# A change to a kernel

A Trainium2 kernel in raw Bass. Each change is traced through the code before it is run; then its result is given, and at the end why.

## The inputs

From the reference program:

~~~python
D_MODEL = 1024
BATCH = 1
SEQ = 512
DEPTH = 1
D_MIX = D_MODEL
N_GROUPS = 4
GROUP_W = D_MIX // N_GROUPS
A_HEADS = 4
A_QK_DIM = GROUP_W // A_HEADS // 2
A_V_DIM = 2 * A_QK_DIM
B_HEADS = 4
B_HEAD_DIM = GROUP_W // B_HEADS
MOBA_BLOCK = 256
MOBA_TOPK = 3
C_HEADS = 4
C_V_DIM = GROUP_W // C_HEADS
C_K_DIM = C_V_DIM // 2
GLA_RANK = 16
GLA_TAU = 16.0
GLA_CHUNK = 64
D_WIDTH = GROUP_W
D_BLOCKS = 4
D_BLOCK_DIM = D_WIDTH // D_BLOCKS
CONV_W = 4
LRU_C = 8.0
N_EXPERTS = 32
TOP_K = 4
D_FF = D_MODEL
SWIGLU_ALPHA = 1.702
SWIGLU_LIMIT = 7.0
MOE_BLOCK = 128
Q_BLOCK = 128
EPS = 1e-6
A_Q = A_HEADS * 2 * A_QK_DIM
A_K = A_HEADS * 2 * A_QK_DIM
A_V = A_HEADS * A_V_DIM
B_Q = GROUP_W
B_K = GROUP_W
B_V = GROUP_W
C_Q = C_HEADS * C_K_DIM
C_K = C_HEADS * C_K_DIM
C_V = C_HEADS * C_V_DIM
C_G = GLA_RANK
C_R = C_HEADS * C_V_DIM
D_X = D_WIDTH
D_G = D_WIDTH
D_IN = A_Q + A_K + A_V + B_Q + B_K + B_V + C_Q + C_K + C_V + C_G + C_R + D_X + D_G
DEPTH_2 = 2
NSA_HEADS = 8
N_SELECT = 16
def setup_inputs(seed=0):
    out = dict(first_inputs(seed))
    for name, value in second_inputs(seed + 1).items():
        if name != "x":
            out[name + "_2"] = value
    return out
def setup_inputs(seed=0):
    import zlib
    import numpy as np
    out = dict(_drawn_inputs(seed))
    spreads = {}
    factors = {'a_q_gain': 6.613,
     'a_k_gain': 6.739,
     'a_lam_q1': 2.844,
     'a_lam_k1': 4.531,
     'a_lam_q2': 200.0,
     'b_q_gain': 8.0,
     'b_k_gain': 8.0,
     'c_b_g': 6.244,
     'c_out_gain': 6.771,
     'd_b_a': 8.0,
     'd_b_x': 8.0,
     'router_b': 4.732,
     'exp_b_up': 8.0,
     'exp_b_down': 8.0,
     'cmp_pos_k_2': 7.894,
     'mla_q_norm_2': 8.0,
     'mla_kv_norm_2': 3.315,
     'nsa_out_norm_2': 4.198,
     'mla_out_norm_2': 4.234,
     'mlp_norm_2': 2.885}
    for name, (base, spread) in spreads.items():
        noise = np.random.default_rng([zlib.crc32(name.encode()), seed]).standard_normal(out[name].shape)
        drawn = base * np.exp(spread * noise) if base else spread * noise
        out[name] = __import__('jax').numpy.asarray(drawn.astype(out[name].dtype))
    for name, factor in factors.items():
        out[name] = (out[name] * factor).astype(out[name].dtype)
    return out
~~~

## The kernel

This version passes the check below. Parts that the changes do not touch are left out, as marked.

~~~python
import math
from contextlib import ExitStack, contextmanager
import numpy as np
import concourse.bass as bass
from concourse import mybir
F32 = mybir.dt.float32
BF16 = mybir.dt.bfloat16
F32R = mybir.dt.float32r
I32 = mybir.dt.int32
U32 = mybir.dt.uint32
ALU = mybir.AluOpType
ACT = mybir.ActivationFunctionType
X = mybir.AxisListType.X
P = 128
S = 512
NT = S // P
D = 1024
ND = D // P
EPS = 1e-6
NEG = -1e30
COL = 512
SLOTS = 3
SLOT = ND * COL
# ... lines 24 to 33 left out
NE, TOPK, FF = 32, 4, 1024
BR = 32
PARTS = P // BR
# ... lines 37 to 41 left out
YCOLS = D // PARTS
# ... lines 43 to 64 left out
        self.engine, self.sem, self.n = engine, sem, 0
# ... lines 66 to 131 left out
FIRST_MOD = 2 * D // COL
NARROW = 256
IN1 = [(c, c + NARROW) for c in range(0, 2048, NARROW)] + [(2048, 2176), (2176, 2320), (2320, 2576), (2576, 2832)]
IN2 = [(1024, 1536), (1536, 1720), (0, 512), (512, 1024)]
def chunk_view(k, key):
    n = k.chunk_no[key]
    base = (n % SLOTS) * SLOT
    _, parts = k.plan[n]
    return [k.ring[:, base + off:base + off + size].rearrange("p (k n) -> p k n", n=width)
            for off, size, _, width in parts]
def wait_chunk(k, eng, key):
    n = k.chunk_no[key]
    eng.wait_ge(k.ring_loaded[n % SLOTS], k.loaded_at[n])
def load_chunks(k, sp, last_key):
    limit = k.chunk_no[last_key] + SLOTS if last_key is not None else SLOTS - 1
    while k.next_load <= min(limit, k.load_end):
# ... lines 148 to 150 left out
        base = (n % SLOTS) * SLOT
# ... lines 152 to 160 left out
def split_chunk(k, key):
    (w,) = chunk_view(k, key)
    if key not in k.split_no:
# ... lines 164 to 170 stand in the diff
        k.last_group[k.chunk_no[job.chunk]] = first + n + 1
    k.n_groups += len(jobs)
    chunks = list(dict.fromkeys(job.chunk for job in jobs))
    opening_job = {job.chunk: n for n, job in reversed(list(enumerate(jobs)))}
    order = {e: [n for n, j in enumerate(jobs) if j.eng == e] for e in ("act", "dve")}
    rank = {n: i for e in order for i, n in enumerate(order[e])}
    finish_rank = {n: i for i, n in enumerate(n for n, j in enumerate(jobs) if j.finish)}
    with ExitStack() as ctx:
        evac_done = {e: nc.alloc_semaphore(f"{name}_{e}_evacuated") for e in order}
        evac_step = {e: nc.alloc_semaphore(f"{name}_{e}_step") for e in order}
        hi_made, lo_made = nc.alloc_semaphore(f"{name}_hi_made"), nc.alloc_semaphore(f"{name}_lo_made")
        finished = nc.alloc_semaphore(f"{name}_finished")
        bank = [ctx.enter_context(nc.psum_tensor(f"{name}_bank{i}", [P, COL], F32)) for i in range(banks)]
        turn_bank = [ctx.enter_context(nc.psum_tensor(f"{name}_turn{i}", [P, COL], F32)) for i in range(turns)]
        opening = NormTurn(k, f"{name}_norm", norm, k.hT, ctx, bank + turn_bank, room) if norm is not None else ready
        behind = tails(ctx, bank, turn_bank, evac_done, rank) if tails else []
        if opening is None and behind and behind[0].first is None:
            opening = behind[0]
        aside = beside and beside(ctx, evac_done)
        block = ctx.enter_context(nc.Block())
        for tail in behind:
# ... lines 192 to 195 left out
        def pieces(c):
            blocks = chunk_view(k, chunks[c])[0].shape[1]
# ... lines 198 to 207 left out
        def _(pe):
# ... lines 209 to 221 left out
            def in_halves(first, tail):
                half = S // 2
                for h in range(2):
                    tail.wait_tiles(pe, h * NT // 2 + NT // 2)
                    for n, job in enumerate(jobs[first:first + NT], first):
                        if h == 0 and n == first + 2:
                            tail.turn(pe, NT - 1)
                        if h == 0 and n >= banks:
                            pe.wait_ge(evac_done[jobs[n - banks].eng], rank[n - banks] + 1)
# ... lines 231 to 243 left out
            for n, job in enumerate(jobs):
# ... lines 245 to 248 left out
                if halved is not None and halved <= n < halved + NT:
                    if n == halved:
                        in_halves(n, behind[0])
                    continue
                if n >= banks:
                    e = jobs[n - banks].eng
                    pe.wait_ge(evac_done[e], rank[n - banks] + 1)
                opens = n == opening_job[job.chunk]
                starts = {at.start: piece for piece, at in pieces(chunks.index(job.chunk))} if opens else {}
                out = bank[n % banks][:job.m, :job.n]
                for i, (lhsT, rhs) in enumerate(job.mm):
                    if opening and n == 0:
                        opening.wait_block(pe, i)
                    if inner:
                        inner(behind, pe, n, i)
# ... lines 264 to 273 left out
                mm.then_inc(k.groups_done, 1)
            for tail in behind:
                tail.tensor_end(pe)
        def work(eng, e, split):
# ... lines 278 to 284 stand in the diff
            if opening:
                opening.scalar_halves(eng) if e == "act" else opening.vector_halves(eng)
            for n, job in enumerate(jobs):
                for tail in behind:
# ... lines 289 to 293 left out
                if job.eng == e:
# ... lines 295 to 299 left out
                    job.evac(e, chain, bank[n % banks][:job.m, :job.n]).then_inc(evac_done[e], 1)
# ... lines 301 to 305 left out
                for tail in behind:
# ... lines 307 to 325 left out
        def _(dve):
            def split(c):
                (w,), halves = chunk_view(k, chunks[c]), split_chunk(k, chunks[c])
                for piece, at in pieces(c):
                    dve.wait_ge(hi_made, piece + 1)
                    if gain is None:
                        lo = nc.vector.tensor_tensor(halves.lo[:, at], w[:, at], halves.hi[:, at].bitcast(F32), ALU.subtract)
                    else:
                        for j in range(at.start, at.stop):
                            lo = nc.vector.scalar_tensor_tensor(halves.lo[:, j], w[:, j], gain[:, j:j + 1], halves.hi[:, j].bitcast(F32), ALU.mult, ALU.subtract)
                    lo.then_inc(lo_made, 1)
            work(dve, "dve", split)
def copy_to(k, dst, scale=None, bias=None):
# ... lines 339 to 356 left out
def split_transpose_stage(k, name, blocks, ready):
    nc = k.nc
    with ExitStack() as ctx:
        turned, hi_made, lo_made = (nc.alloc_semaphore(f"{name}_{s}") for s in ("turned", "hi_made", "lo_made"))
# ... lines 361 to 370 left out
        def _(act):
            for n, (src, dst, factor) in enumerate(sources):
                if n >= len(ready):
                    act.wait_ge(turned, n - len(ready) + 1)
                nc.scalar.activation(dst.hi, src, ACT.Copy, scale=factor).then_inc(hi_made, 1)
        @block.vector
        def _(dve):
            for n, (src, dst, factor) in enumerate(sources):
                dve.wait_ge(hi_made, n + 1)
                nc.vector.scalar_tensor_tensor(dst.lo, src, factor, dst.hi.bitcast(F32), ALU.mult, ALU.subtract).then_inc(lo_made, 1)
class NormTurn:
    def __init__(self, k, name, parts, dst, ctx, bank, room):
# ... lines 383 to 388 left out
        self.squared, self.rooted, self.inverted, self.spread = (
            nc.alloc_semaphore(f"{name}_{s}") for s in ("squared", "rooted", "inverted", "spread"))
        self.turned, self.whole, self.hi_made, self.lo_made = (
            nc.alloc_semaphore(f"{name}_{s}") for s in ("turned", "whole", "hi_made", "lo_made"))
# ... lines 393 to 400 left out
        _, scale, shift = self.parts[j // self.per]
# ... lines 402 to 431 left out
    def scalar_halves(self, act):
        nc = self.k.nc
        for j in range(ND):
            scale, shift = self.columns(j)
            act.wait_ge(self.turned, j + 1)
            if self.shifts:
                if j >= 2:
                    act.wait_ge(self.lo_made, j - 1)
                nc.scalar.activation(self.y[j % 2], self.bank[j][:], ACT.Identity, scale=scale, bias=shift).then_inc(self.whole, 1)
                nc.scalar.activation(self.dst.hi[:, j, :], self.bank[j][:], ACT.Identity, scale=scale, bias=shift).then_inc(self.hi_made, 1)
            else:
                nc.scalar.activation(self.dst.hi[:, j, :], self.bank[j][:], ACT.Copy, scale=scale).then_inc(self.hi_made, 1)
    def vector_halves(self, dve):
        nc = self.k.nc
        for j in range(ND):
# ... lines 447 to 449 left out
            if self.shifts:
                dve.wait_ge(self.whole, j + 1)
                nc.vector.tensor_tensor(self.dst.lo[:, j, :], self.y[j % 2], hi, ALU.subtract).then_inc(self.lo_made, 1)
            else:
                nc.vector.scalar_tensor_tensor(self.dst.lo[:, j, :], self.bank[j][:], scale, hi, ALU.mult, ALU.subtract).then_inc(self.lo_made, 1)
    def wait_block(self, pe, j):
        pe.wait_ge(self.lo_made, j + 1)
class TileNorm:
    def __init__(self, k, name, ctx, xn, dst, bank, evac_done=None, rank=None, first=None, halves_ahead=False, junk=None, x_loaded=None, gain_loaded=None):
        self.k, self.xn, self.dst, self.bank, self.evac_done, self.rank, self.first = k, xn, dst, bank, evac_done, rank, first
        self.halves_ahead, self.junk, self.x_loaded, self.gain_loaded = halves_ahead, junk, x_loaded, gain_loaded
        self.squared, self.rooted, self.inverted, self.scaled, self.turned, self.hi_made, self.lo_made = (
            k.nc.alloc_semaphore(f"{name}_{s}") for s in ("squared", "rooted", "inverted", "scaled", "turned", "hi_made", "lo_made"))
# ... lines 463 to 501 left out
    def hi(self, act, t):
        for h in range(2):
            hi, _, turned = self.half(t, h)
            act.wait_ge(self.turned, 2 * t + h + 1)
            self.k.nc.scalar.activation(hi, turned, ACT.Copy).then_inc(self.hi_made, 1)
    def lo(self, dve, t):
        for h in range(2):
            hi, lo, turned = self.half(t, h)
            dve.wait_ge(self.hi_made, 2 * t + h + 1)
            self.k.nc.vector.tensor_tensor(lo, turned, hi.bitcast(F32), ALU.subtract).then_inc(self.lo_made, 1)
# ... lines 512 to 572 left out
class RawTurn(TileNorm):
# ... lines 574 to 576 left out
    def invert(self, dve, t):
        dve.wait_ge(self.rooted, t + 1)
        self.k.nc.vector.reciprocal(self.inv[:, t:t + 1], self.rms[:, t:t + 1]).then_inc(self.inverted, 1)
# ... lines 580 to 601 left out
    def vector_halves(self, dve):
        self.lo(dve, 0)
        self.lo(dve, 1)
        self.invert(dve, 0)
        self.invert(dve, 1)
        self.lo(dve, 2)
        self.invert(dve, 2)
        self.invert(dve, 3)
        self.lo(dve, 3)
class SummedTurn(RawTurn):
# ... lines 612 to 627 stand in the diff
            dve.wait_ge(self.x_home[t], 16)
# ... lines 629 to 636 stand in the diff
        act.wait_ge(self.added, self.whole(t))
        super().square(act, t)
    def turn(self, pe, t):
        k = self.k
        pe.wait_ge(self.added, self.whole(t))
# ... lines 642 to 652 left out
    def inner(self, pe, n, i):
        if n + 1 < NT and i == ND // 2:
            self.turn(pe, n + 1)
    def scalar_halves(self, act):
# ... lines 657 to 659 left out
        self.square(act, 1)
        self.hi(act, 2)
        self.square(act, 2)
# ... lines 663 to 687 stand in the diff
        squared, rooted, inverted, gained, made = (nc.alloc_semaphore(f"{name}_{s}") for s in ("squared", "rooted", "inverted", "gained", "made"))
        turned, stored, spilled = (nc.alloc_semaphore(f"{name}_{s}") for s in ("turned", "stored", "spilled"))
        squares = ctx.enter_context(nc.sbuf_tensor(f"{name}_squares", [P, 2, D], BF16))
        ss, rms, inv = (ctx.enter_context(nc.sbuf_tensor(f"{name}_{s}", [P, NT], F32)) for s in ("ss", "rms", "inv"))
# ... lines 692 to 742 left out
def attention_stage(k, name, steps, last_key=None, beside=None):
    nc = k.nc
    maps, n_steps = 2, len(steps)
    with ExitStack() as ctx:
        def sem(s):
            return nc.alloc_semaphore(f"{name}_{s}")
# ... lines 749 to 820 left out
        def _(act):
# ... lines 822 to 831 left out
            def take(n):
# ... lines 833 to 836 left out
                nc.scalar.activation(pt[:, b, 0, 0:nk], tr[0][:, 0:nk], ACT.Copy).then_inc(taken_act, 1)
            def lift(n):
# ... lines 839 to 842 left out
                nc.scalar.activation(heads[:, b, :], ov[b][:, 2 * P:3 * P], ACT.Copy).then_inc(lifted, 1)
# ... lines 844 to 895 left out
class MixRest:
    def __init__(self, k, tok, mod_rows, mod_dram, ctx, out_taken, made):
# ... lines 898 to 900 left out
        self.squared, self.summed, self.rooted, self.inverted = (nc.alloc_semaphore(f"head_norm_{s}") for s in ("squared", "summed", "rooted", "inverted"))
        self.rows_stored, self.rows_spread = nc.alloc_semaphore("mod_rows_stored"), nc.alloc_semaphore("mod_rows_spread")
# ... lines 903 to 943 left out
def opening_stage(k, a, tok, glow, dxg):
# ... lines 945 to 950 left out
    with ExitStack() as ctx:
        def sb(s, shape):
            return ctx.enter_context(nc.sbuf_tensor(f"open_{s}", shape, F32))
        def sem(s):
            return nc.alloc_semaphore(f"open_{s}")
# ... lines 956 to 1071 left out
class Modulated:
    def __init__(self, k, name, y, scale, shift, dst):
        self.k, self.y, self.scale, self.shift, self.dst = k, y, scale, shift, dst
        self.whole = [k.nc.alloc_semaphore(f"{name}_whole_{e}") for e in ("dve", "act")]
        self.hi_made, self.lo_made = k.nc.alloc_semaphore(f"{name}_hi_made"), k.nc.alloc_semaphore(f"{name}_lo_made")
# ... lines 1077 to 1089 left out
    def vector_halves(self, dve):
        nc = self.k.nc
        def whole(j):
            nc.vector.tensor_scalar(self.y[j], self.y[j], self.scale[:, j:j + 1], self.shift[:, j:j + 1], ALU.mult, ALU.add).then_inc(self.whole[0], 1)
# ... lines 1094 to 1106 left out
    def gpsimd(self, pool):
        k = self.k
        k.nc.gpsimd.memset(k.lru_w[:], 0.0).then_inc(self.cleared, 1)
        for dst, src in k.small:
            pool.dma_start(dst, src, allow_slow_non_contiguous=True).then_inc(self.loaded, 16)
        pool.wait_ge(self.cleared, 1)
        for dst, src in k.lru_blocks:
            pool.dma_start(dst, src).then_inc(self.loaded, 16)
        pool.wait_ge(self.loaded, 16 * self.count)
# ... lines 1116 to 1125 left out
def project1_stage(k, tok, fm, glow, dxg):
    jobs = []
# ... lines 1128 to 1148 left out
    split_gemm_stage(k, "in1", jobs, last_key=("in1", len(IN1) - 1), ready=Modulated(k, "in1_norm", turned_x(tok), k.scale1, k.shift1, k.hT),
                     wave=NT, beside=lambda ctx, evac_done: SmallLoads(k, ctx))
def mixing_stage(k, a, tok, fm, glow, dxg, qk, mod_rows):
# ... lines 1152 to 1163 left out
    with ExitStack() as ctx:
        def sem(s):
            return nc.alloc_semaphore(f"mixing_{s}")
        def sb(s, shape, dt=F32):
# ... lines 1168 to 1355 left out
        def _(act):
# ... lines 1357 to 1372 left out
            def take_turned(n):
# ... lines 1374 to 1376 left out
                nc.scalar.activation(qk[:, n, :], turn_bank[n % 4][:], ACT.Copy, scale=k.gain_cols[:, n // 2:n // 2 + 1]).then_inc(turn_taken[0], 1)
# ... lines 1378 to 1441 left out
        def _(dve):
# ... lines 1443 to 1524 left out
            nc.vector.tensor_tensor(ex[:].rearrange("p (n s) -> p n s", s=SUB), bs, bs[:, :, SUB // 2:SUB // 2 + 1].to_broadcast([P, S // SUB, SUB]),
                                    ALU.subtract).then_inc(diffed, 1)
# ... lines 1527 to 1605 left out
def out_jobs(k, keys, width, gate=None):
    jobs = []
# ... lines 1608 to 1614 left out
def split_hT(k, name):
    with k.nc.sbuf_tensor(f"{name}_hi", [P, ND, S], F32R) as hi, k.nc.sbuf_tensor(f"{name}_lo", [P, ND, S], F32R) as lo:
        k.hT = Halves(hi, lo)
        yield
def part1(k, a, mod_dram, h2_dram, x_dram):
    nc = k.nc
    narrow = [P, 2, 2, ND * NARROW]
    with ExitStack() as ctx:
# ... lines 1623 to 1629 left out
        with cleared_semaphores(nc):
            with split_hT(k, "hT_in1"):
                with nc.sbuf_tensor("in1_w", narrow, F32R) as k.w_split:
                    opening_stage(k, a, tok, glow, dxg)
                    project1_stage(k, tok, fm, glow, dxg)
            k.gain_cols = ctx.enter_context(nc.sbuf_tensor("gain_cols", [P, len(k.gains)], F32))
            with nc.sbuf_tensor("qk1", [P, 8, S], F32) as qk, \
                    nc.sbuf_tensor("mod_rows", [P, 6 * D // COL - FIRST_MOD, COL // PARTS], F32) as mod_rows:
# ... lines 1638 to 1657 left out
                    steps += [diffs[2 * n], mobas[n], diffs[2 * n + 1]]
                steps += diffs[10:] + mobas[5:]
                attention_stage(k, "mix", steps, beside=lambda ctx, out_taken: MixRest(k, tok, mod_rows, mod_dram, ctx, out_taken, 5 * 3 + 6))
# ... lines 1661 to 1666 stand in the diff
                                                  for j in range(2)],
                                  [(dxg[:, 2 + j, :], k.hT[:, 6 + j, :]) for j in range(2)])
            with nc.sbuf_tensor("out1_w", narrow, F32R) as k.w_split, nc.sbuf_tensor("gated", [P, NARROW], F32) as k.gated:
                out1_stage(k, a, tok_at, h2_dram, x_dram)
def out1_stage(k, a, at, h2_dram, x_dram):
# ... lines 1672 to 1676 left out
    jobs = [by_chunk[n] for n in order]
    final = [order.index(late + NT + t) for t in range(NT)]
    held = []
    def tails(ctx, job_bank, bank, evac_done, rank):
        held.append(Routing(k, ctx, at, job_bank, bank, evac_done, rank, final, h2_dram, x_dram))
        return held
    def loads(sp, behind, aside):
        routing = behind[0]
# ... lines 1685 to 1708 left out
class Routing:
    first = 0
    def __init__(self, k, ctx, at, job_bank, bank, evac_done, rank, final, h2_dram, x_dram):
        self.k, self.bank, self.evac_done, self.rank, self.final, self.h2_dram, self.x_dram = k, bank, evac_done, rank, final, h2_dram, x_dram
        nc = k.nc
        def sem(s):
            return nc.alloc_semaphore(f"route_{s}")
        def sb(s, shape, dt=F32):
# ... lines 1717 to 1721 left out
        def laid(s, shape, dt=F32):
# ... lines 1723 to 1726 left out
        choices = NT * TOPK
# ... lines 1728 to 1768 left out
    def normalize(self, act, t):
        act.wait_ge(self.inverted, t + 1)
        self.k.nc.scalar.activation(self.xn[:, t, :], self.k.x[:, t, :], ACT.Copy, scale=self.inv[:, t:t + 1]).then_inc(self.scaled, 1)
        act.wait_ge(self.scaled, t + 1)
        act.dma_start(self.h2_dram[t * P:(t + 1) * P, :], self.xn[:, t, :]).then_inc(self.stored, 16)
    def take_first(self, act, t):
        act.wait_ge(self.turned, 2 * t + 1)
        self.k.nc.scalar.activation(self.hT[:, t % 2, 0:ND // 2, :], self.turn_bank[0][:].rearrange("p (j s) -> p j s", s=P), ACT.Copy).then_inc(self.taken_act, 1)
    def take_part(self, act, t):
# ... lines 1778 to 1780 left out
        self.k.nc.scalar.activation(self.part[:, t % 2, :], self.part_bank, ACT.Copy).then_inc(self.part_taken, 1)
# ... lines 1782 to 1818 left out
    def invert(self, dve, t):
        dve.wait_ge(self.rooted, t + 1)
        self.k.nc.vector.reciprocal(self.inv[:, t:t + 1], self.rms[:, t:t + 1]).then_inc(self.inverted, 1)
# ... lines 1822 to 1855 left out
    def place(self, dve):
        k, nc, chain = self.k, self.k.nc, self.chain
        choices = NT * TOPK
# ... lines 1859 to 1863 left out
        nc.vector.tensor_tensor(self.start[:], self.ends[:], self.blocks[:], ALU.subtract).then_inc(self.started, 1)
# ... lines 1865 to 1867 left out
        for t in range(NT):
            nc.vector.tensor_tensor(self.chosen[:, self.of(t)], self.hot[:, self.of(t)], self.place_of[:, t, :].unsqueeze(1).to_broadcast([P, TOPK, NE]), ALU.mult).then_inc(self.rank_known, 1)
# ... lines 1870 to 1875 left out
        shape = [P, choices, BR]
# ... lines 1877 to 1882 left out
        nc.vector.tensor_tensor(self.e[:], self.best[:, :, 0:TOPK], self.best[:, :, 0:1].to_broadcast([P, NT, TOPK]), ALU.subtract).then_inc(self.shifted, 1)
# ... lines 1884 to 1891 left out
        for t in range(NT):
            at = self.of(t)
            nc.vector.tensor_tensor(self.row_gate[:, at], self.row_hot[:, at], k.gates[:, t, :].unsqueeze(2).to_broadcast([P, TOPK, BR]), ALU.mult).then_inc(self.gated, 1)
# ... lines 1895 to 1897 left out
        at, shape = self.of(t), [P, TOPK, LISTS]
        return self.k.nc.vector.tensor_tensor(self.blk_hot[:, at], self.k.block_row[:, 0:LISTS].unsqueeze(1).to_broadcast(shape),
                                 self.dest[:, at].unsqueeze(2).to_broadcast(shape), ALU.is_equal)
    def gpsimd(self, pool):
        k, ops = self.k, self.k.nc.gpsimd
        pool.wait_ge(self.started, 1)
        ops.tensor_scalar(k.first[:, 0:NE], self.start[0:1, :], 1.0 / BR, None, ALU.mult)
        ops.tensor_scalar(k.first[:, NE:NE + 1], self.ends[0:1, NE - 1:], 1.0 / BR, None, ALU.mult)
        ops.tensor_scalar(k.first[:, NE + 1:], self.ends[0:1, NE - 1:], 1.0 / BR, -1.0, ALU.mult, ALU.add)
        pool.wait_ge(self.place_listed, 1)
        ops.tensor_copy(k.moe_index[:], k.row_from[:, 0:1]).then_inc(k.indexed, 1)
        pool.wait_ge(k.indexed, 1)
        pool.wait_ge(self.stored, 16 * NT)
        pool.indirect_dma_start(k.mod[:, 0, 0:2 * P], None, self.h2_dram.rearrange("s (q n) -> (s q) n", q=PARTS),
                                bass.IndirectOffsetOnAxis(ap=k.moe_index[:], axis=0), bounds_check=S * PARTS - 1, oob_is_err=False).then_inc(k.gathered, 16)
# ... lines 1913 to 1998 left out
def output_home(k, t, c):
    slot = k.chunk_no[("in2", 0, 2 if t % 2 else 1)] % SLOTS
    if t == 2 and c < len(k.y_room):
        return k.y_room[c]
    return k.ring[:, slot * SLOT + D * c:slot * SLOT + D * c + D]
def load_outputs(k, sp, t):
    for c in range(TOPK):
        sp.dma_start(output_home(k, t, c), k.y_dram[c * S + t * P:c * S + (t + 1) * P, :]).then_inc(k.y_back[t][c], 16)
# ... lines 2007 to 2013 left out
def expert_stage(k, a, h2_dram, x_dram):
# ... lines 2015 to 2017 left out
    with ExitStack() as ctx:
        def sem(s):
            return nc.alloc_semaphore(f"moe_{s}")
        def sb(s, shape, dt=F32):
            return ctx.enter_context(nc.sbuf_tensor(f"moe_{s}", shape, dt))
# ... lines 2023 to 2030 left out
        rows_turn = nc.alloc_sbuf_tensor_at("moe_rows_turn", [P, YCOLS], F32, offset=k.expert_small + 64 + 4 * (UPW + YCOLS))[:]
        rowsT, hidT, turned_by_part = (t.rearrange("p (n r) -> p n r", r=BR) for t in (rowsT, hidT, rows_turn))
        rows_by_run, hid_by_run = (t.rearrange("p (c n) -> p n c", n=ND) for t in (rows, hid))
        index, place = k.moe_index, nc.alloc_sbuf_tensor_at("moe_place", [P, 1], U32, offset=k.expert_small + 32)
        whole = k.mod[:, 3, 0:YCOLS]
        out_scale = k.mod[:, 2, UPW + YCOLS:D]
        bias_up, bias_down, bias_row = k.mod[:, 2, 0:UPW], k.mod[:, 2, UPW:UPW + YCOLS], nc.alloc_sbuf_tensor_at("moe_bias_row", [P, UPW + YCOLS], F32, offset=k.expert_small + 64)
# ... lines 2038 to 2042 left out
        up_done, down_done, up_taken, down_taken = sem("up_done"), sem("down_done"), sem("up_taken"), sem("down_taken")
        gate_ready, sig_ready, hid_ready, step = sem("gate"), sem("sig"), sem("hid"), sem("step")
        hid_taken = sem("hid_taken")
# ... lines 2046 to 2051 stand in the diff
        b_down = a["exp_b_down"][0].rearrange("e (q n) -> e q n", q=PARTS)
        h2_parts = h2_dram.rearrange("s (q n) -> (s q) n", q=PARTS)
        y_parts = k.y_dram.rearrange("s (q n) -> (s q) n", q=PARTS)
        def load_bias(eng, e):
# ... lines 2056 to 2061 left out
        def _(sp):
# ... lines 2063 to 2091 left out
            sp.sem_inc(chunk_free, 1)
            for t in range(NT):
                sp.dma_start(k.x[:, t, :], x_dram[t * P:(t + 1) * P, :]).then_inc(k.x_back[t], 16)
            sp.wait_ge(down_done, blocks * DOWNS + DOWNS)
# ... lines 2096 to 2103 stand in the diff
                nc.gpsimd.tensor_copy(index[:], k.row_from[:, bass.ds(b, 1)]).then_inc(indexed, 1)
                pool.wait_ge(indexed, copies)
                pool.sem_inc(waited, 1)
                pool.indirect_dma_start(rows, None, h2_parts, bass.IndirectOffsetOnAxis(ap=index[:], axis=0),
# ... lines 2108 to 2192 left out
        def _(act):
            def open_gate(b):
                act.wait_ge(gate_ready, b + 1)
                nc.scalar.activation(sig, gate, ACT.Sigmoid, scale=ALPHA).then_inc(sig_ready, 1)
            act.wait_ge(row_zeroed, 1)
            load_bias(act, 0)
# ... lines 2199 to 2204 stand in the diff
                nc.vector.stream_shuffle(dst, src, [0] * BR).then_inc(bias_spread, 1)
                dve.wait_ge(bias_spread, e * 2 + (part + 1))
                dve.sem_inc(bias_seen, 1)
# ... lines 2208 to 2230 left out
            def output(b):
# ... lines 2232 to 2234 left out
                nc.vector.tensor_tensor(whole, down[:, 0:YCOLS], bias_down, ALU.add).then_inc(down_taken, 1)
                dve.wait_ge(down_taken, b + 1)
                dve.wait_ge(y_free, b)
                nc.vector.scalar_tensor_tensor(y, whole, k.row_gate[:, bass.ds(b, 1)], out_scale, ALU.mult, ALU.mult).then_inc(y_ready, 1)
# ... lines 2239 to 2261 left out
            with dve.Fori(1, NE) as e:
                begin = first_block(dve, e)
                open_expert(e)
                hidden(begin)
                output(begin)
                turn_hidden(begin)
# ... lines 2268 to 2273 stand in the diff
    yield
    nc.clear_and_free_semaphores(nc.allocated_since(held))
    nc.all_engine_barrier()
KC, VC, KS, VS, KW, VW, GA, CQ, CKV, KR = 512, 640, 768, 896, 1024, 1152, 1280, 1304, 1560, 1688
IN2_W = 1720
class Rotation:
    def __init__(self, k, l, tok, o, gates, pos, ctx, evac_done, first=0, before=None):
        self.k, self.l, self.tok, self.o, self.gates, self.pos, self.evac_done = k, l, tok, o, gates, pos, evac_done
        self.first, self.before = first, before or {"act": 0, "dve": 0}
        nc = k.nc
        self.turned, self.added, self.latest = (nc.alloc_semaphore(f"rot{l}_{s}") for s in ("turned", "added", "latest"))
        self.kw_turned, self.kw_added = nc.alloc_semaphore(f"rot{l}_kw_turned"), nc.alloc_semaphore(f"rot{l}_kw_added")
        self.summed, self.rooted, self.inverted, self.normed = (nc.alloc_semaphore(f"rot{l}_{s}") for s in ("summed", "rooted", "inverted", "normed"))
        self.pos_loaded = k.pos_loaded
        self.r = k.gain_row[:, 0:H2 * DK2]
        self.ss, self.rms, self.inv = (ctx.enter_context(nc.sbuf_tensor(f"rot{l}_{s}", [P, 2, NT], F32)) for s in ("ss", "rms", "inv"))
# ... lines 2290 to 2294 left out
    def gpsimd(self, pool):
        ops, k = self.k.nc.gpsimd, self.k
        kw = self.tok[:, :, KW:KW + P].rearrange("p t (n w) -> p t n w", w=DK2)
        r = self.o[:, 2:4, :].rearrange("p a (b n w) -> p (a b) n w", n=G2, w=DK2)[:, 0:NT]
        shape, half = list(kw.shape), DK2 // 2
        c, s = (x[:].unsqueeze(2).to_broadcast(shape) for x in (k.cos_a, k.sin_a))
        pool.wait_ge(self.evac_done["act"], self.before["act"] + 2)
        pool.wait_ge(self.evac_done["dve"], self.before["dve"] + 2)
        ops.tensor_tensor(r[:, :, :, 0:half], kw[:, :, :, half:], s[:, :, :, 0:half], ALU.mult).then_inc(self.kw_turned, 1)
        ops.tensor_tensor(r[:, :, :, half:], kw[:, :, :, 0:half], s[:, :, :, half:], ALU.mult).then_inc(self.kw_turned, 1)
        pool.wait_ge(self.kw_turned, 2)
        ops.tensor_tensor(kw, kw, c, ALU.mult).then_inc(self.kw_turned, 1)
        pool.wait_ge(self.kw_turned, 3)
        ops.tensor_tensor(kw, kw, r, ALU.add).then_inc(self.kw_added, 1)
# ... lines 2309 to 2324 left out
    def turn(self, dve, v, r, cos, sin, dst=None):
        ops, shape, half = self.k.nc.vector, list(v.shape), v.shape[-1] // 2
        if self.rounds:
            dve.wait_ge(self.added, self.rounds)
# ... lines 2329 to 2334 left out
        if dst is None:
            ops.tensor_tensor(v, v, r, ALU.add).then_inc(self.added, 1)
        else:
            ops.tensor_tensor(dst, v.rearrange("p (g r) w -> p r g w", g=G2), r.rearrange("p (g r) w -> p r g w", g=G2), ALU.add).then_inc(self.added, 1)
# ... lines 2339 to 2363 left out
def scaled_rows(k, dst, inv, inverted, t):
    scale = inv[:, t:t + 1]
    def evac(e, chain, psum):
        chain.engine.wait_ge(inverted, t + 1)
        if e == "act":
            return k.nc.scalar.activation(dst, psum, ACT.Copy, scale=scale)
        return k.nc.vector.tensor_scalar(dst, psum, scale, None, ALU.mult)
    return evac
def project2_jobs(k, l, tok, inv=None, inverted=None):
    jobs = []
    for c, (c0, c1) in enumerate(IN2):
        w = split_chunk(k, ("in2", l, c))
        for t in range(NT):
# ... lines 2377 to 2379 left out
            jobs.append(Job(mm, P, c1 - c0, evac, engine_of(len(jobs)), ("in2", l, c)))
    return jobs
def project2_stage(k, l, tok, o, gates, pos, x_dram):
    nc = k.nc
    inverted = nc.alloc_semaphore(f"in2_inverted{l}")
# ... lines 2385 to 2396 stand in the diff
        load_chunks(k, sp, ("out1", D // NARROW - 1))
# ... lines 2398 to 2404 stand in the diff
    nc = k.nc
    half = CB // 4
    cmp_done, up_done = k.n_groups + 1, k.n_groups + 2
# ... lines 2408 to 2411 left out
    with ExitStack() as ctx:
        def sb(s, shape):
            return ctx.enter_context(nc.sbuf_tensor(f"prep{l}_{s}", shape, F32))
        def sem(s):
            return nc.alloc_semaphore(f"prep{l}_{s}")
        lat = sb("lat", [P, 3, S])
        pair = [sb(f"pair_{kv}", [P, S]) for kv in "kv"]
# ... lines 2419 to 2431 left out
        paired, placed = sem("paired"), sem("placed")
# ... lines 2433 to 2564 left out
        def _(act):
            def take_up(n):
                act.wait_ge(upped, n + 1)
                nc.scalar.activation(*up_out(n), ACT.Copy).then_inc(up_act, 1)
            for i, gain in ((0, k.q_norm[:, l, 0:1]), (2, k.kv_norm[:, l, :])):
                act.wait_ge(lat_turned, i + 1)
                nc.scalar.activation(lat[:, i, :], bank[i], ACT.Copy, scale=gain).then_inc(lat_act, 1)
            for r in (0, 2):
                act.wait_ge(q_turned, r + 1)
                nc.scalar.activation(qT[:, r, :], bank[4 + r], ACT.Copy, scale=SCALE).then_inc(q_act, 1)
            for j, b in ((1, 3), (0, 2)):
                act.wait_ge(ks_turned, 2 - j)
                nc.scalar.activation(ksT[:, j, :], bank[b], ACT.Copy).then_inc(ks_taken, 1)
# ... lines 2578 to 2580 left out
            for h in range(H2):
                nc.scalar.activation(mkT[DN:DQ, h, :], bank[3][DN:DQ, :], ACT.Copy).then_inc(kr_spread, 1)
# ... lines 2583 to 2587 left out
            for g in range(G2):
                nc.scalar.activation(kcmp[64 * g:64 * g + 64, :], bank[2][64 * g:64 * g + 64, g * CPAD:(g + 1) * CPAD], ACT.Copy).then_inc(kcmp_made, 1)
            for n in (16, 18):
                take_up(n)
            def take_q(h):
                act.wait_ge(mq_turned, h + 1)
                nc.scalar.activation(mqT[:, h, :], bank[4 + h % 4][:DQ, :], ACT.Copy, scale=MSCALE).then_inc(mq_taken, 1)
# ... lines 2595 to 2605 left out
            for g, b in enumerate((bank[3], bank[1])):
                act.wait_ge(ca_turned, g + 1)
                nc.scalar.activation(pT[:, g, :], b, ACT.Copy).then_inc(ca_taken, 1)
        @block.vector
        def _(dve):
# ... lines 2611 to 2614 left out
            def pair_up(i, b, turns):
                dve.wait_ge(kc_turned, turns)
                for g in range(G2):
                    for parity in range(2):
                        nc.vector.tensor_copy(pair[i][64 * parity:64 * parity + 64, g * 256:(g + 1) * 256],
                                              b[64 * g:64 * g + 64, :].rearrange("p (n a) -> p n a", a=2)[:, :, parity]).then_inc(paired, 1)
            def place(i, pairs):
                dve.wait_ge(paired, pairs)
# ... lines 2623 to 2669 left out
            for g, sc in enumerate((bank[2], bank[0])):
# ... lines 2671 to 2675 left out
                nc.vector.tensor_tensor(s[g][:], s[g][:], top[:, g].unsqueeze(3).to_broadcast(shape), ALU.subtract).then_inc(shifted, 1)
# ... lines 2677 to 2719 left out
def mlp_jobs(k, l, u, relu, made):
    nc = k.nc
    quarter = FF2 // 4 // P
    jobs = []
# ... lines 2724 to 2747 left out
def feed_stage(k, l, tok, o, gates, pos, u, relu, out):
    nc = k.nc
    next_l = l + 1 if l + 1 < LAYERS else None
    jobs = out_jobs(k, [("out2", l, n) for n in range(2)], COL)
# ... lines 2752 to 2754 left out
    if next_l is not None:
        jobs += project2_jobs(k, next_l, tok)
        k.pos_loaded = nc.alloc_semaphore(f"pos_loaded{next_l}")
    gain_loaded, stored = nc.alloc_semaphore(f"gain_loaded{l}"), nc.alloc_semaphore(f"out_stored{l}")
    xn = [relu[:].rearrange("p a s -> p (a s)")]
    ob = tok[:, :, H2 * DQ:H2 * DQ + 512]
    def loads(sp, behind, aside):
        sp.dma_start(k.gain_row[:], row(k.a["mlp_norm_2"][l])).then_inc(gain_loaded, 16)
        load_chunks(k, sp, ("ff1", l, 3))
        sp.wait_ge(behind[0].scaled, NT)
        sp.dma_start(k.gain_row[:], row(k.a["final_norm_2"] if next_l is None else k.a["attn_norm_2"][next_l])).then_inc(gain_loaded, 16)
        load_chunks(k, sp, ("ff2", l, 1, 3))
        if next_l is None:
            for t in range(NT):
                sp.wait_ge(behind[1].scaled, t + 1)
# ... lines 2770 to 2774 left out
    def tails(ctx, job_bank, bank, evac_done, rank):
# ... lines 2776 to 2778 left out
    def rotation(ctx, evac_done):
        return Rotation(k, next_l, tok, o, gates, pos, ctx, evac_done, fed, {e: sum(job.eng == e for job in jobs[:fed]) for e in ("act", "dve")})
    split_gemm_stage(k, f"feed{l}", jobs, banks=6, turns=2, tails=tails, halved=mixed, loads=loads,
                     norm=[(o, k.nsa_norm[:, l, :], None), (ob, k.mla_norm[:, l, :], None)], room=tok[:, 0:3, 0:S],
                     beside=None if next_l is None else rotation)
def part2(k, a, x_dram, out):
    nc = k.nc
    with ExitStack() as ctx:
        def sb(s, shape):
            return ctx.enter_context(nc.sbuf_tensor(s, shape, F32))
        gates, pos = sb("gates2", [P, NT, H2, 3]), sb("cmp_pos", [P, 2, CB // 2])
        half = FF2 // 4 // P * S
        at = (nc.sbuf_base + 31) // 32 * 32
        sb("feed_room", [P, D + 2 * half])
        relu = nc.alloc_sbuf_tensor_at("mlp_relu", [P, 2, S], F32, offset=at)
        u = Halves(*(nc.alloc_sbuf_tensor_at(f"mlp_u_{s}", [P, half // S, S], F32R, offset=at + 4 * (D + i * half)) for i, s in enumerate(("hi", "lo"))))
        o = nc.alloc_sbuf_tensor_at("nsa_o", [P, NT, 512], F32, offset=at)
# ... lines 2796 to 2802 stand in the diff
            with cleared_semaphores(nc):
                with split_hT(k, f"feed_hT{l}"), nc.sbuf_tensor(f"feed_w{l}", [P, 2, 2, SLOT], F32R) as k.w_split:
                    feed_stage(k, l, tok, o, gates, pos, u, relu, out[0])
                if l + 1 < LAYERS:
                    latent_stages(k, l + 1, tok, o, gates, pos)
class Program:
# ... lines 2809 to 2821 left out
    def sb(self, name, shape, dt=F32):
        return self.ctx.enter_context(self.nc.sbuf_tensor(name, shape, dt))
# ... lines 2824 to 2849 left out
def build(nc, a, out):
# ... lines 2851 to 2854 left out
    with ExitStack() as ctx:
# ... lines 2856 to 2868 left out
        k.attn_norm = k.loaded("attn_norm", [P, LAYERS, ND], *layers("attn_norm_2"))
# ... lines 2870 to 2874 left out
        k.ring_loaded = [nc.alloc_semaphore(f"ring_loaded{i}") for i in range(SLOTS)]
        k.groups_done = nc.alloc_semaphore("groups_done")
        k.small_pool_loaded = nc.alloc_semaphore("small_pool_loaded")
        k.gathered, k.y_stored, k.indexed = (nc.alloc_semaphore(f"moe_{s}") for s in ("gathered", "y_stored", "indexed"))
        k.y_dram = y_dram
        k.y_back = [[nc.alloc_semaphore(f"y_back{t}_{c}") for c in range(TOPK)] for t in range(NT)]
        k.x_back = [nc.alloc_semaphore(f"x_back{t}") for t in range(NT)]
        k.gain_row = nc.alloc_sbuf_tensor_at("gain_row", [P, D], F32, offset=(nc.sbuf_base + 31) // 32 * 32)
        with cleared_semaphores(nc), ExitStack() as k.ctx:
# ... lines 2884 to 2918 left out
            k.expert_loaded = [nc.alloc_semaphore(f"expert_loaded{c}") for c in range(CHUNKS)]
            k.split_no = {}
            part1(k, a, mod_dram, h2_dram, x_dram)
            with nc.sbuf_tensor("expert_room", [P, k.expert_words], F32):
                expert_stage(k, a, h2_dram, x_dram)
        with nc.sbuf_tensor("gain_room", [P, D], F32):
# ... lines 2925 to 2940 left out
~~~

## The check

Each version is built for the chip and then run in the instruction-level simulator with its race detector on. The run must end, and the outputs must be finite and agree with the reference within bounds. A version can fail by a data race, a semaphore race, a deadlock, NaN or inf, wrong values, a read of memory that it has not written, or a refusal by the build. The simulator fills memory that was never written with NaN and refuses most reads of bytes that still belong to an earlier tile. The race detector takes semaphore waits and drains, with what follows from them, as order. Queue order serves between TensorE's matmuls and transposes, except in the row-tile case below; on another engine it does not order a compute instruction's write after an earlier compute instruction's read, whatever the distance. It also counts as data races, when nothing orders them, two engines on one PSUM bank and 32-partition quadrant, reads included; two matmuls from different row tiles of one tiling mode into one bank and quadrant; and two Pool instructions in which different Q7 cores both read or both write the same 16 partitions, the cores being counted from each operand's start partition. A wait on an engine's compute instruction covers its earlier compute instructions. Most reads of SBUF or PSUM bytes last written under another tensor's name are refused, padding included.

## Change 1, to the kernel above

~~~diff
--- before.py
+++ after.py
@@ -164,7 +164,7 @@
         k.split_no[key] = len(k.split_no)
     at = k.w_split[:, k.split_no[key] % 2, :, 0:w.shape[1] * w.shape[2]].rearrange("p s (k n) -> p s k n", n=w.shape[2])
     return Halves(at[:, 0], at[:, 1])
-def split_gemm_stage(k, name, jobs, banks=8, last_key=None, norm=None, room=None, beside=None, ready=None, wave=1, turns=0, tails=None, halved=None, loads=None, gain=None, inner=None):
+def split_gemm_stage(k, name, jobs, banks=8, last_key=None, norm=None, room=None, beside=None, ready=None, wave=1, turns=0, tails=None, halved=None, loads=None, gain=None, inner=None, split_ahead=False):
     nc = k.nc
     first = k.n_groups
     for n, job in enumerate(jobs):
@@ -278,7 +278,7 @@
             chain = Chain(eng, evac_step[e])
             if opening:
                 opening.scalar_sums(eng) if e == "act" else opening.vector_diagonals(eng)
-            if ready is None:
+            if ready is None and not split_ahead:
                 split(0)
             else:
                 eng.nop().then_inc(hi_made if e == "act" else lo_made, PIECES)
@@ -612,16 +612,9 @@
     def __init__(self, k, name, ctx, dst, bank, junk, x_loaded, inv, inverted):
         super().__init__(k, name, ctx, dst, bank, junk, None, inv, inverted)
         self.x_home, self.issued = x_loaded, 0
-        self.added, self.paired = k.nc.alloc_semaphore(f"{name}_added"), k.nc.alloc_semaphore(f"{name}_paired")
+        self.added = k.nc.alloc_semaphore(f"{name}_added")
     def whole(self, t):
-        return TOPK + (TOPK - 1) * t
-    def gpsimd(self, pool):
-        k = self.k
-        for t in range(1, NT):
-            for c in (2, 3):
-                pool.wait_ge(k.y_back[t][c], 16)
-            pair = [output_home(k, t, c) for c in (2, 3)]
-            k.nc.gpsimd.tensor_tensor(pair[0], pair[0], pair[1], ALU.add).then_inc(self.paired, 1)
+        return TOPK * (t + 1)
     def add(self, dve, t, c):
         k = self.k
         if c == 0:
@@ -629,8 +622,6 @@
         else:
             dve.wait_ge(self.added, self.issued)
         dve.wait_ge(k.y_back[t][c], 16)
-        if t >= 1 and c == 2:
-            dve.wait_ge(self.paired, t)
         k.nc.vector.tensor_tensor(k.x[:, t, :], k.x[:, t, :], output_home(k, t, c), ALU.add).then_inc(self.added, 1)
         self.issued += 1
     def square(self, act, t):
@@ -663,25 +654,22 @@
         self.hi(act, 3)
         self.square(act, 3)
     def vector_halves(self, dve):
-        for c in range(TOPK):
-            self.add(dve, 0, c)
-        self.add(dve, 1, 0)
-        self.add(dve, 1, 1)
+        def add(t, *choices):
+            for c in choices:
+                self.add(dve, t, c)
+        add(0, 0, 1, 2, 3)
+        add(1, 0, 1)
         self.lo(dve, 0)
-        self.add(dve, 1, 2)
-        self.add(dve, 2, 0)
+        add(1, 2, 3)
+        add(2, 0, 1)
         self.lo(dve, 1)
-        self.invert(dve, 0)
-        self.add(dve, 2, 1)
-        self.add(dve, 2, 2)
-        self.add(dve, 3, 0)
+        add(2, 2, 3)
+        add(3, 0)
         self.lo(dve, 2)
-        self.invert(dve, 1)
-        self.add(dve, 3, 1)
-        self.add(dve, 3, 2)
-        self.invert(dve, 2)
+        add(3, 1, 2, 3)
         self.lo(dve, 3)
-        self.invert(dve, 3)
+        for t in range(NT):
+            self.invert(dve, t)
 def norm_rows_stage(k, name, src, dst, gain, shift, store, hT=None, spill=None):
     nc = k.nc
     with ExitStack() as ctx:
@@ -1661,6 +1649,7 @@
         w2_at = (nc.sbuf_base + 31) // 32 * 32
         k.expert_small, k.expert_words = tok_at + 5 * 4 * half, (w2_at - tok_at) // 4 + 8 * half
         k.expert_w2 = nc.alloc_sbuf_tensor_at("expert_w2", [P, 8 * half], F32, offset=w2_at)
+        k.split_at = w2_at + 1280
         with split_hT(k, "hT_out1"):
             split_transpose_stage(k, "turn_mix", [(columns_of(tok, c0 + j * P, P), k.hT[:, 2 * g + j, :], factor)
                                                   for g, c0, factor in ((0, OUT_A, k.gain_cols[:, 4:5]), (1, OUT_B, 1.0), (2, CR, k.gain_cols[:, 5:6]))
@@ -2046,6 +2035,11 @@
         y_ready, y_free = sem("y_ready"), sem("y_free")
         up, down = ps("up"), ps("down")
         rows_scaled = sem("rows_scaled")
+        next_key = ("in2", 0, 0)
+        (next_w,) = chunk_view(k, next_key)
+        next_split = nc.alloc_sbuf_tensor_at("next_split", [P, 2, SLOT], F32R, offset=k.split_at)
+        next_hi, next_lo = (next_split[:, i, :].rearrange("p (k n) -> p k n", n=next_w.shape[2]) for i in range(2))
+        next_hi_made = sem("next_hi_made")
         affine = [k.row_affine[:, i, :].unsqueeze(2).to_broadcast([P, ND, BR]) for i in range(2)]
         block = ctx.enter_context(nc.Block())
         b_up = a["exp_b_up"][0].rearrange("e (s q n) -> e q s n", s=2, q=PARTS)
@@ -2096,8 +2090,7 @@
             sp.sem_inc(chunk_free, 1)
             sp.wait_ge(y_stored, blocks * 16)
             sp.sem_inc(chunk_free, 1)
-            for t in range(2):
-                load_outputs(k, sp, t)
+            load_outputs(k, sp, 0)
         @block.gpsimd
         def _(pool):
             def gather(b, copies):
@@ -2199,6 +2192,9 @@
             open_gate(0)
             with act.Fori(1, first_block(act, NE)) as b:
                 open_gate(b)
+            wait_chunk(k, act, next_key)
+            for j in range(ND):
+                nc.scalar.activation(next_hi[:, j], next_w[:, j], ACT.Copy, scale=k.attn_norm[:, 0, j:j + 1]).then_inc(next_hi_made, 1)
         @block.vector
         def _(dve):
             def spread_bias(dst, src, e, part):
@@ -2268,6 +2264,9 @@
                 spread_bias(bias_down, bias_row[:, UPW:], e, 1)
                 rest(e)
             output(first_block(dve, NE))
+            for j in range(ND):
+                dve.wait_ge(next_hi_made, j + 1)
+                nc.vector.scalar_tensor_tensor(next_lo[:, j], next_w[:, j], k.attn_norm[:, 0, j:j + 1], next_hi[:, j].bitcast(F32), ALU.mult, ALU.subtract)
 @contextmanager
 def cleared_semaphores(nc):
     held = nc.snapshot_sems()
@@ -2385,12 +2384,13 @@
     k.pos_loaded = nc.alloc_semaphore(f"pos_loaded{l}")
     def loads(sp, behind, aside):
         norm = behind[0]
+        load_outputs(k, sp, 1)
         sp.wait_ge(norm.added, norm.whole(0))
         load_outputs(k, sp, 2)
+        sp.wait_ge(norm.added, norm.whole(1))
+        load_outputs(k, sp, 3)
         k.load_end = k.chunk_no[("in2", l, 1)]
         load_chunks(k, sp, ("out1", D // NARROW - 1))
-        sp.wait_ge(norm.added, norm.whole(1))
-        load_outputs(k, sp, 3)
         aside.sync(sp)
         sp.wait_ge(norm.added, norm.whole(NT - 1))
         k.load_end = len(k.plan) - 1
@@ -2398,7 +2398,7 @@
         load_chunks(k, sp, ("in2", l, 3))
     with nc.sbuf_tensor(f"in2_inv{l}", [P, NT], F32) as inv:
         jobs = project2_jobs(k, l, tok, inv, inverted)
-        split_gemm_stage(k, f"in2_{l}", jobs, banks=6, turns=2, loads=loads, gain=k.attn_norm[:, l, :], inner=lambda behind, pe, n, i: behind[0].inner(pe, n, i),
+        split_gemm_stage(k, f"in2_{l}", jobs, banks=6, turns=2, loads=loads, split_ahead=True, gain=k.attn_norm[:, l, :], inner=lambda behind, pe, n, i: behind[0].inner(pe, n, i),
                          tails=lambda ctx, job_bank, bank, evac_done, rank: [SummedTurn(k, f"in2_norm{l}", ctx, k.hT, bank, tok[:, 0, 0:D], k.x_back, inv, inverted)],
                          beside=lambda ctx, evac_done: Rotation(k, l, tok, o, gates, pos, ctx, evac_done))
 def prepare_stage(k, l, tok, o, gates, pos, qT, ksT, mqT, mkT, mv):
@@ -2796,7 +2796,8 @@
         tok = nc.alloc_sbuf_tensor_at("tok2", [P, NT, IN2_W], F32, offset=at + 4 * NT * 512)
         k.y_room = [tok[:, t, 0:D] for t in (2, 3)]
         with cleared_semaphores(nc):
-            with split_hT(k, "in2_hT"), nc.sbuf_tensor("in2_w", [P, 2, 2, SLOT], F32R) as k.w_split:
+            with split_hT(k, "in2_hT"), nc.sbuf_tensor("in2_room", [P, (k.split_at - nc.sbuf_base) // 4 + 4 * SLOT], F32):
+                k.w_split = nc.alloc_sbuf_tensor_at("in2_w", [P, 2, 2, SLOT], F32R, offset=k.split_at)
                 project2_stage(k, 0, tok, o, gates, pos, x_dram)
             latent_stages(k, 0, tok, o, gates, pos)
         for l in range(LAYERS):
~~~

### Trace

1. The hunks, in order:
- `split_gemm_stage` gains `split_ahead`. With it set, `split(0)` is replaced by a `nop` that adds PIECES to `hi_made` or `lo_made`.
- `SummedTurn` loses `paired` and its Pool pair sums. `whole(t)` becomes `TOPK * (t + 1)`, and `add` loses the wait on `paired`.
- `vector_halves` issues four adds per tile and moves the four `invert` calls to the end.
- `k.split_at = w2_at + 1280` is set.
- The expert stage gets a tensor `next_split` [P, 2, SLOT] at `k.split_at` and the semaphore `next_hi_made`.
- SP in the expert stage loads only outputs 0.
- ACT writes `next_hi`, eight instructions. DVE writes `next_lo`, eight instructions.
- `loads` of project2 now loads outputs 1, 2 and 3 in that order.
- The project2 call passes `split_ahead=True`.
- `part2` allocates `in2_room`, and places `in2_w` at `k.split_at`.

2. Are the sums complete? Tile 0 adds choices 0 to 3, so `added` reaches 4 = whole(0). Tile 1 adds 0, 1, then 2, 3 after `lo(0)`: 8 = whole(1). Tile 2 reaches 12. Tile 3 adds 0, then 1, 2, 3: 16 = whole(3). The calls never interleave tiles, so each threshold means that tile's four adds. Choice 3 used to arrive through the Pool sum into home 2; it is now added directly. Each add waits for `y_back[t][c]` at 16, and non-first adds also wait `added >= issued`. The values are the same up to rounding.

3. Are the output homes reused safely? Tile 0 uses the ring slot of chunk ("in2", 0, 1), and tile 1 that of chunk 2. Tile 2 takes two homes in `y_room` and the rest in tile 0's slot, issued after `added >= 4`. Tile 3 takes tile 1's slot, issued after `added >= 8`. Each overwrite follows the last reading add. Tile 1's load moved to the next stage, before any add of tile 1, and its slot is not overwritten sooner there: `load_end` is set afterwards to chunk 1, and chunk 1's load could touch tile 0's and tile 2's slot. `load_end = chunk_no[("in2", l, 1)]` was already set at the same point relative to tile 2's load, but the body of `load_chunks` is partly left out. The argument there is "out1" last chunk plus SLOTS, so whether chunk 1 is issued cannot be formed from the printed lines. Nothing printed shows a new overlap.

4. Can moving `invert` behind `lo(3)` deadlock? Evacuation of job 0 waits `inverted >= 1`. TensorE needs `turn(n + 1)` at jobs 0, 1 and 2, and the first bank wait is at job n = 6, since `banks=6`. The four turns are therefore issued without any evacuation. `lo(3)` needs `hi(3)`, which ACT issues before its evacuations. DVE then reaches all four inverts. No cycle.

5. Does the removed `gpsimd` method leave a caller? The tail loop around `for tail in behind:` at the block's start is left out, so that call is not judged. The readers of `paired` that are printed are gone.

6. The skipped split. `hi_made` and `lo_made` each get PIECES from one `nop` on each engine, in place of the increments of `split(0)`. The Trainium skill page on PSUM warns that a nop's increment is no completion signal for earlier engine work, but the chunk's halves were written in the expert stage, before the block end and the barrier in `cleared_semaphores`. The order in time closes.

7. Legality of the new instructions. `nc.scalar.activation(..., Copy, scale=[P,1])` into F32R in SBUF, and `scalar_tensor_tensor` with two SBUF inputs starting at partition 0, match the form of the old split with `gain`. `next_lo` reads `next_hi` under its own name after `next_hi_made >= j + 1`, for j = 0 to 7. `next_w` is ring data and is awaited by ACT through `wait_chunk`. DVE follows ACT. Legal.

8. Does `next_split` write over live expert data? It starts 1280 bytes into `expert_w2`, which begins at `w2_at`, and covers 2 * 4096 * 4 = 32768 bytes per partition. Down products read that region. ACT's only gate after the last `open_gate` is the load of chunk ("in2", 0, 0). SP's lines for that load are left out, so whether it follows the last `down_done` cannot be said. This is a possible race, not a proven one.

9. Who writes the bytes that TensorE reads for the first in2 chunk? `project2_jobs` calls `split_chunk(k, ("in2", l, c))`, which takes views of `k.w_split`. That is the tensor `in2_w`, [P, 2, 2, SLOT] at `k.split_at`. The slot is `k.split_no[key] % 2`. IN1 has 8 + 4 = 12 chunks and out1 has 1024 / 256 = 4. If each is registered once, the key gets 16 and slot 0, so `in2_w[:, 0, 0]` and `in2_w[:, 0, 1]` coincide byte for byte with `next_split[:, 0]` and `next_split[:, 1]`. Addresses and layout agree.

10. Do the names agree? Every write of chunk 0's halves to those bytes is through `nc.alloc_sbuf_tensor_at("next_split", ...)`. The read is through `nc.alloc_sbuf_tensor_at("in2_w", ...)`. With `split_ahead` the call of `split(0)` is gone, and it was the only write under `in2_w` for chunk 0. The `nop`s write nothing. `in2_room` is a reservation, with no write. So job 0's first matmul on `w` = slot 0 reads bytes last written under another tensor's name, which the check refuses. Were the slot 1 instead, the bytes would be unwritten or of another tensor, with the same kind of refusal. Other overlays printed, such as the ring homes, `y_room` as views of `tok`, and `k.expert_w2`, do not close it: the homes are written and read through the same tensor.

11. Space. The old `in2_w` took 65536 bytes; the new room adds the distance from `sbuf_base` to `k.split_at`. That distance needs left-out constants, so the total cannot be formed.

12. Weighing. The sums, homes and inverts hold as far as printed. The overlap with `expert_w2` is possible only by an unseen load order. The read under the name `in2_w` of bytes written as `next_split` is met on every schedule at the first job of project2. The forecast is a refused read there.

Verdict before the run: it reads memory that it has not written, or goes out of bounds (chance of passing: 8 in 100).

### Result

The version read memory that it had not written, or went out of bounds.

~~~text
RuntimeError: Attempt to read data for sbuf tensor in2_w_9521 (id: 156) accessed memory that's potentially conflicting with
  - next_split_5243 (line 2040, 
~~~

## Trying a fix

Steps 9 and 10 found this. The read tensor of the message is `in2_w`, id 156, taken by `project2_jobs`. The conflicting one is `next_split`, whose number, line 2040, is its allocation in the expert stage. One tensor must serve the writes and the read.

~~~diff
--- before.py
+++ after.py
@@ -2038,6 +2038,7 @@
         next_key = ("in2", 0, 0)
         (next_w,) = chunk_view(k, next_key)
-        next_split = nc.alloc_sbuf_tensor_at("next_split", [P, 2, SLOT], F32R, offset=k.split_at)
-        next_hi, next_lo = (next_split[:, i, :].rearrange("p (k n) -> p k n", n=next_w.shape[2]) for i in range(2))
+        k.w_split = nc.alloc_sbuf_tensor_at("in2_w", [P, 2, 2, SLOT], F32R, offset=k.split_at)
+        next_split = split_chunk(k, next_key)
+        next_hi, next_lo = next_split.hi, next_split.lo
         next_hi_made = sem("next_hi_made")
         affine = [k.row_affine[:, i, :].unsqueeze(2).to_broadcast([P, ND, BR]) for i in range(2)]
@@ -2798,5 +2799,4 @@
         with cleared_semaphores(nc):
             with split_hT(k, "in2_hT"), nc.sbuf_tensor("in2_room", [P, (k.split_at - nc.sbuf_base) // 4 + 4 * SLOT], F32):
-                k.w_split = nc.alloc_sbuf_tensor_at("in2_w", [P, 2, 2, SLOT], F32R, offset=k.split_at)
                 project2_stage(k, 0, tok, o, gates, pos, x_dram)
             latent_stages(k, 0, tok, o, gates, pos)
~~~

Both stages now use one handle, and `split_chunk` picks the half that `project2_jobs` reads, so the refusal should go. The handle outlives its stage as `k.expert_w2` does, and `in2_room` still reserves the bytes. It spans the same 65536 bytes as before, so no space is added. The remaining risk is step 8: ACT may write over live expert weights if chunk 0 is loaded before the last down product that reads them. That rests on left-out lines. Chance of passing: 76 in 100.

The patched version passed the check.

The pass confirms the naming fault and shows no second one in the simulator; the patched version was not run on a chip. The patch only quiets the check: addresses, values and order stay the same, and `split_chunk` merely registers the key earlier. Nothing of the change is given up. The forecast's risk from step 8 was a guess at left-out lines, and the check reported no such race.

## Why change 1 failed

The deciding rule is the check's own: most reads of bytes last written under another tensor's name are refused, this one too, even at equal addresses. Before the change, `split(0)` wrote chunk 0 through the same `k.w_split` that TensorE then read. The `nop` under `split_ahead=True` writes nothing. By the code's address arithmetic a chip would read the intended halves, so only the checker objects (not run on a chip).

The trace in hindsight. The forecast before the first run was right. Steps 9 and 10 decided it.

Step 3 is false where it says `load_end` "was already set at the same point relative to tile 2's load". It used to follow `load_outputs(k, sp, 2)` directly; now `sp.wait_ge(norm.added, norm.whole(1))` and `load_outputs(k, sp, 3)` stand between. Step 2's sentence that choice 3 used to arrive through the Pool sum holds only for tiles 1 to 3; the old code already added all four choices of tile 0 directly.

Steps 3, 5, 8 and 11 rested on left-out lines, and so did two premises of step 4: that the tail is the opening, and that `turn` waits for no evacuation. The order of `hi(3)` before ACT's evacuations then follows from the printed `scalar_halves` and `work`. Step 9's slot 0 also assumed a count of `split_no` that left-out lines make; the message bears it out, since only slot 0 of `in2_w` overlaps `next_split`. The patched version keeps the same ring loads, removed Pool method, write address, `invert` order and room. It passes, which settles those doubts for the simulator only.

To carry over. When a stage precomputes data for a later one and the later writer is skipped, check that the early write and the later read use the same tensor object, since this check refuses most reads of bytes last written under another tensor's name, even at equal addresses.
